# A change to a kernel

A Trainium2 kernel in raw Bass. Each change is traced through the code before it is run; then its result is given, and at the end why.

## The inputs

From the reference program:

~~~python
D_MODEL = 1024
BATCH = 1
SEQ = 256
DEPTH = 2
CHUNK = 64
N_MIXERS = 2
N_HEADS_A = 16
HEAD_DIM_A = D_MODEL // N_HEADS_A
LEFT_CHUNKS = 8
BAND = (LEFT_CHUNKS + 1) * CHUNK
REL_CLIP = 128
N_HEADS_B = 16
HEAD_DIM_B = D_MODEL // N_HEADS_B
SB_BLOCK = 128
D_FF = 2816
ALPHA = (2.0 * DEPTH) ** 0.25
BETA = (8.0 * DEPTH) ** -0.25
LN_EPS = 1e-5
N_A_LAYERS = (DEPTH + N_MIXERS - 1) // N_MIXERS
N_B_LAYERS = DEPTH // N_MIXERS
kernel_name = "hybrid_chunked_relbias_stickbreaking_macaron_deepnorm"
_drawn_inputs = setup_inputs
def setup_inputs(seed: int = 0) -> dict:
    key = jax.random.key(seed)
    ks = jax.random.split(key, 16)
    d_sc = D_MODEL ** -0.5
    f_sc = D_FF ** -0.5
    x = jax.random.normal(ks[0], (BATCH, SEQ, D_MODEL), jnp.float32)
    def qkv_weights(k, n):
        kq, kk, kv = jax.random.split(k, 3)
        wq = jax.random.normal(kq, (n, D_MODEL, D_MODEL), jnp.float32) * d_sc
        wk = jax.random.normal(kk, (n, D_MODEL, D_MODEL), jnp.float32) * d_sc
        wv = jax.random.normal(kv, (n, D_MODEL, D_MODEL), jnp.float32) * (d_sc * BETA)
        return jnp.concatenate([wq, wk, wv], axis=-1)
    w_qkv_a = qkv_weights(ks[1], N_A_LAYERS)
    w_o_a = jax.random.normal(ks[2], (N_A_LAYERS, D_MODEL, D_MODEL), jnp.float32) * (d_sc * BETA)
    rel_bias = jax.random.normal(ks[3], (2 * REL_CLIP + 1, N_HEADS_A), jnp.float32) * 0.5
    w_qkv_b = qkv_weights(ks[4], N_B_LAYERS)
    w_o_b = jax.random.normal(ks[5], (N_B_LAYERS, D_MODEL, D_MODEL), jnp.float32) * (d_sc * BETA)
    ffn_w_gate = jax.random.normal(ks[6], (DEPTH, 2, D_MODEL, D_FF), jnp.float32) * d_sc
    ffn_w_up = jax.random.normal(ks[7], (DEPTH, 2, D_MODEL, D_FF), jnp.float32) * d_sc
    ffn_w_down = jax.random.normal(ks[8], (DEPTH, 2, D_FF, D_MODEL), jnp.float32) * (f_sc * BETA)
    ln_g = 1.0 + 0.02 * jax.random.normal(ks[9], (DEPTH, 3, D_MODEL), jnp.float32)
    ln_b = 0.02 * jax.random.normal(ks[10], (DEPTH, 3, D_MODEL), jnp.float32)
    return {"x": x, "w_qkv_a": w_qkv_a, "w_o_a": w_o_a, "rel_bias": rel_bias,
            "w_qkv_b": w_qkv_b, "w_o_b": w_o_b, "ffn_w_gate": ffn_w_gate,
            "ffn_w_up": ffn_w_up, "ffn_w_down": ffn_w_down, "ln_g": ln_g, "ln_b": ln_b}
def setup_inputs(seed=0):
    import zlib
    import numpy as np
    out = dict(_drawn_inputs(seed))
    spreads = {}
    factors = {'rel_bias': 4.443}
    for name, (base, spread) in spreads.items():
        noise = np.random.default_rng([zlib.crc32(name.encode()), seed]).standard_normal(out[name].shape)
        drawn = base * np.exp(spread * noise) if base else spread * noise
        out[name] = __import__('jax').numpy.asarray(drawn.astype(out[name].dtype))
    for name, factor in factors.items():
        out[name] = (out[name] * factor).astype(out[name].dtype)
    return out
~~~

## The kernel

This version passes the check below. Parts that the changes do not touch are left out, as marked.

~~~python
from contextlib import ExitStack
import concourse.bass as bass
from concourse import mybir
F32 = mybir.dt.float32
F32R = mybir.dt.float32r
ALU = mybir.AluOpType
ACT = mybir.ActivationFunctionType
AX_X = mybir.AxisListType.X
P = 128
SEQ, D, FF, HEADS, HD = 256, 1024, 2816, 16, 64
DEPTH = 2
ROWS = SEQ // P
KD = D // P
KF = FF // P
HALF = D // 2
CHUNK_F = 256
CHUNKS = FF // CHUNK_F
CLIP = 128
ATT_CHUNK = 64
GROUP = 4
GROUPS = HEADS // GROUP
PAIRS = HEADS // 2
SCALE = HD ** -0.5
ALPHA = (2.0 * DEPTH) ** 0.25
EPS = 1e-5
MASKED = -1e30
EARLY = [(0, 0, 1), (0, 1, 2), (0, 2, 3), (0, 3, 4), (1, 0, 2), (1, 2, 4)]
WARM_UP = 10
FIRST_ROW = 2 * CHUNK_F + SEQ
FIRST_X = [(0, 1), (1, 2), (2, 3), (3, 4), (4, 6), (6, 8)]
TURN_BETWEEN = [(6, 0), (7, 1)]
TURN_BETWEEN_MIX = [(3, 0), (5, 1)]
HELD = 3
RAW = 4
SPLIT = 5
UNITS_FFN = 2 * CHUNKS + KF // 2
VPARTS = 2
UNITS_MIX = 2 * VPARTS + PAIRS + GROUPS
FFN_UNIT = [0, UNITS_FFN + UNITS_MIX, 2 * UNITS_FFN + UNITS_MIX, 3 * UNITS_FFN + 2 * UNITS_MIX]
MIX_UNIT = [UNITS_FFN, 3 * UNITS_FFN + UNITS_MIX]
UNITS = 4 * UNITS_FFN + 2 * UNITS_MIX
FFN_NORM = [0, 2, 3, 5]
MIX_NORM = [1, 4]
PIECES = [(0, 2), (2, 4), (4, 8)]
PARTS = len(PIECES)
NORMS = 3 * DEPTH
NORM_UNIT = [MIX_UNIT[0], FFN_UNIT[1], FFN_UNIT[2], MIX_UNIT[1], FFN_UNIT[3], UNITS]
NORM_SCALE = [(2 * ALPHA, 4 * EPS), (ALPHA, EPS), (2 * ALPHA, 4 * EPS)] * DEPTH
MIX_ORDER = [("v", 0, 0), ("v", 0, 1), ("qk", 0), ("v", 1, 0), ("qk", 1), ("v", 1, 1), ("qk", 2), ("qk", 3),
             ("qk", 4), ("qk", 5), ("o", 0), ("qk", 6), ("o", 1), ("qk", 7), ("o", 2), ("o", 3)]
RELEASED = [("v", 0, 0), ("v", 0, 1), ("qk", 0), ("qk", 1), ("qk", 2), ("qk", 3), ("qk", 4), ("v", 1, 0),
            ("qk", 5), ("v", 1, 1), ("qk", 6), ("qk", 7), ("o", 0), ("o", 1), ("o", 2), ("o", 3)]
FILL_FIRST = [("v", 0, (0, 1, 2, 3))]
FILL = [[("v", 0, (4, 5))], [("v", 0, (6, 7))], [("v", 1, (0, 1))], [("v", 1, (2, 3))], [("v", 1, (4, 5, 6, 7))],
        [("o", 0, 0, 0)], [("o", 1, 0, 0)],
        [("o", 0, 0, 1), ("o", 0, 1, 0), ("o", 0, 1, 1), ("o", 1, 0, 1), ("o", 2, 0, 0)]]
FILL_TURNED = [("o", 2, 0, 1)]
LAST_OUT = [("o", 1, 1, 0), ("o", 1, 1, 1), ("o", 2, 1, 0), ("o", 2, 1, 1), ("o", 3, 1, 0)]
V_COPIED = {1: 0, 4: 1}
FFN_SLOTS = [j % 4 for j in range(24)] + [4, 0, 1, 2, 3, 0, 4, 2, 3]
MIX_SLOTS = [0, 1, 4, 2, 3, 0, 4, 1, 3, 4, 1, 3, 2, 0, 3, 4]
SLOT = (FFN_SLOTS + MIX_SLOTS + FFN_SLOTS) * DEPTH
assert len(SLOT) == UNITS and len(FFN_SLOTS) == UNITS_FFN and len(MIX_SLOTS) == UNITS_MIX
assert sorted(RELEASED) == sorted(MIX_ORDER)
def mix_unit(m, *unit):
    return MIX_UNIT[m] + MIX_ORDER.index(unit)
def uses_done(n):
    for at in MIX_UNIT:
        if at <= n < at + UNITS_MIX:
            return at + RELEASED.index(MIX_ORDER[n - at]) + 1
    return n + 1
def former(n):
    return max((k for k in range(n) if SLOT[k] == SLOT[n]), default=None)
HI_EARLY = [7, 8, None, None, 12, 13, None, 16]
HI_LATE = [None, 9, 10, 11, None, 14, 15, 17]
LO_EARLY = [None, 8, None, None, 12, 13, None, 16]
LO_LATE = [7, 9, 10, 11, None, 14, 15, 17]
KEYS = 384
SPANS = [(256, 384), (0, 256)]
DIAG = 128
def build(nc, x_in, first_in, units, bias, ln_g, ln_b, table, out):
    with ExitStack() as ctx:
        def sb(name, shape, dt=F32):
            return ctx.enter_context(nc.sbuf_tensor(name, shape, dt))
        def sem(name):
            return ctx.enter_context(nc.semaphore(name))
# ... lines 87 to 93 left out
        hT_hi = sb("hT_hi", [P, KF, SEQ], F32R)
        hT_lo = sb("hT_lo", [P, KF, SEQ], F32R)
# ... lines 96 to 98 left out
        def in_hT(which, name, shape):
            size = 4 * shape[1] * shape[2]
            place[which] += size
            assert place[which] <= room[which]
            return nc.alloc_sbuf_tensor_at(name, shape, F32, offset=place[which] - size)
        first = nc.alloc_sbuf_tensor_at("first", [P, KD * FIRST_ROW], F32, offset=room[1] - 4 * KD * FIRST_ROW)
        qkT = [in_hT(0, f"qkT{p}", [P, 2, SEQ]) for p in range(2)]
        v = in_hT(0, "v", [P, ROWS, D])
        probs = [in_hT(1, f"probs{p}", [P, 2, KEYS]) for p in range(2)]
        stick = in_hT(1, "stick", [P, 2, KEYS])
        probsT = in_hT(1, "probsT", [P, 2, KEYS])
        gate_act = sb("gate_act", [P, ROWS, CHUNK_F])
        hidden = sb("hidden", [P, ROWS, CHUNK_F])
        both = sb("both", [P, 2, SEQ])
        hiddenT = sb("hiddenT", [P, SEQ])
        gain = sb("gain", [P, D])
        shift = sb("shift", [P, D])
        rel = [sb(f"rel{p}", [P, 2, 2 * P]) for p in range(2)]
        ident = sb("ident", [P, P])
        restart = sb("restart", [P, KEYS])
        stats = sb("stats", [P, 2, 6])
        mean_var = sb("mean_var", [P, 2])
        var_eps = sb("var_eps", [P, 1])
# ... lines 122 to 128 left out
        psum = ctx.enter_context(nc.psum_tensor("psum", [P, 8, 512], F32))
        GU = [[psum[:, 0, :], psum[:, 1, :]], [psum[:, 2, :], psum[:, 3, :]]]
        TILE = [psum[:, 2:4, :], psum[:, 0:2, :]]
        TURN = psum[:, 4, :]
        Y = [[psum[:, 5, :], psum[:, 6, :]], [psum[:, 7, :], psum[:, 3, :]]]
        def XT(piece):
            a, b = PIECES[piece]
            return psum[:, 4 + piece, 0:(b - a) * P]
        Y_MIX = [[psum[:, 7, :], psum[:, 2, :]], [psum[:, 3, :], psum[:, 1, :]]]
        QK = psum[:, 2:4, :]
        SCORES = [psum[:, 0:2, 0:KEYS], psum[:, 5:7, 0:KEYS]]
        HEADOUT = psum[:, 4, 0:SEQ]
        def V_ACC(part, r):
            return psum[:, r if part == 0 else 7, :]
        raw_loaded = [sem(f"raw_loaded{s}") for s in range(RAW)]
        hi_done, lo_done, unit_used = sem("hi_done"), sem("lo_done"), sem("unit_used")
        first_loaded = [sem(f"first_loaded{i}") for i in range(len(FIRST_X))]
        first_x_loaded = sem("first_x_loaded")
        early_hi, early_lo = sem("early_hi"), sem("early_lo")
        x_loaded = sem("x_loaded")
        norm_loaded = sem("norm_loaded")
# ... lines 150 to 164 left out
        probs_ready, probsT_psum, probsT_done = sem("probs_ready"), sem("probsT_psum"), sem("probsT_done")
        headout_done, headout_hi, headout_lo = sem("headout_done"), sem("headout_hi"), sem("headout_lo")
# ... lines 167 to 171 left out
        def as_gu(t):
            return t.rearrange("p (k n) -> p k n", k=KD // 2) if isinstance(t, bass.AP) else as_gu(t[:])
        def as_qkv(t):
            return t[:].rearrange("p (k n) -> p k n", k=KD)
        def as_rows(t):
            return t.rearrange("p (k n) -> p k n", k=2) if isinstance(t, bass.AP) else as_rows(t[:])
        def first_w(i):
            a, b = FIRST_X[i]
            return first[:, a * FIRST_ROW:a * FIRST_ROW + (b - a) * 2 * CHUNK_F].rearrange(
                "p (k n) -> p k n", k=b - a)
        def first_x(i):
            a, b = FIRST_X[i]
            return first[:, b * FIRST_ROW - (b - a) * SEQ:b * FIRST_ROW].rearrange("p (k n) -> p k n", k=b - a)
        def loads(n):
            return n // RAW + int(n % RAW >= 2)
        def steps(f, c, j):
            return c * 2 + (f * 2 * (CHUNKS - 1) + j + 1)
        def hT_count(f, c, j=1):
            return c * 2 + (f * (2 * CHUNKS - 1) + j + 1)
        def early_wait(eng, k, early, done):
            for i, (n, a, b) in enumerate(EARLY):
                if 4 * n + a == k and b < 4:
                    eng.wait_ge(early, sum(x[2] < 4 for x in EARLY[:i + 1]))
                elif 4 * n + a == k:
                    eng.wait_ge(done, n + 1)
        def wait_v(eng, m, part, r):
            if r == 0:
                eng.wait_ge(v_done, m * VPARTS + part + 1)
            else:
                eng.wait_ge(unit_used, uses_done(mix_unit(m, "v", part, 1)))
        @block.sync
        def _(sp):
            def slot_free(n):
                sp.wait_ge(lo_done, n - RAW + 1)
# ... lines 206 to 224 left out
            for r in range(ROWS):
                for half in range(2):
                    sp.wait_ge(x_ready, ((NORMS - 1) * ROWS + r) * PARTS + 2 + half)
                    rows, cols = slice(r * P, (r + 1) * P), slice(half * HALF, (half + 1) * HALF)
                    sp.dma_start(out[0, rows, cols], x[:, r, cols]).then_inc(stored, 16)
            sp.wait_ge(stored, 2 * 16 * ROWS)
        @block.tensor
        def _(pe):
            def unit_ready(n):
                pe.wait_ge(lo_done, n + 1)
            def transpose_x(t, r, pieces):
                for piece in pieces:
                    pe.wait_ge(x_ready, ((t - 1) * ROWS + r) * PARTS + piece + 1)
                    if r > 0:
                        pe.wait_ge(xT_lo_done, ROWS * PARTS * t + piece + 1)
                    a, b = PIECES[piece]
                    for k in range(a, b):
                        last = pe.transpose(XT(piece)[:, (k - a) * P:(k - a + 1) * P],
                                            x[:, r, k * P:(k + 1) * P], ident[:])
                    last.then_inc(xT_psum, 1)
            def xT_ready(t, r, k):
                for piece, (a, _) in enumerate(PIECES):
                    if a == k:
                        pe.wait_ge(xT_lo_done, (ROWS * t + r) * PARTS + piece + 1)
            def three(acc, st, mv, first, last):
                pe.matmul(acc, st[0], mv[0], start=first, stop=False)
                pe.matmul(acc, st[0], mv[1], start=False, stop=False)
                return pe.matmul(acc, st[1], mv[0], start=False, stop=last)
# ... lines 253 to 338 left out
            def ffn_matmul(f, t, finish):
# ... lines 340 to 342 left out
                else:
                    gate_up(0, 0, 0, n0, False, t, TURN_BETWEEN).then_inc(gu_done, 1)
                    transpose_x(t, 1, (2,))
                    gate_up(1, 0, 0, n0, True, t).then_inc(unit_used, 1)
                chunk_tiles(f, 1, 1, n0 + 2, (lambda: turn_hidden((f * CHUNKS + 1) * ROWS)) if f > 0 else None)
                with pe.Fori(1, CHUNKS // 2) as i:
# ... lines 349 to 362 left out
                for r in range(ROWS):
                    for half in range(2):
# ... lines 365 to 372 left out
                        if not (r == 1 and half == 1):
                            last.then_inc(y_done, 1)
            def v_block(m, part, r, ks, t=None, between=()):
                for k in ks:
                    kh, kk = divmod(k, 4)
                    n = mix_unit(m, "v", part, kh)
                    if r == 0 and kk == 0:
                        unit_ready(n)
                    if (part, r, k) == (1, 1, 0):
                        pe.wait_ge(v_copied, m * 4 + 3)
                    for at, piece in between:
                        if at == k:
                            transpose_x(t, 1, (piece,))
                    if t is not None:
                        xT_ready(t, r, k)
                    rows = slice(r * P, (r + 1) * P)
                    last = three(V_ACC(part, r), (xT_hi[:, k, rows], xT_lo[:, k, rows]),
                                 (as_gu(w_hi[SLOT[n]])[:, kk, :], as_gu(w_lo[SLOT[n]])[:, kk, :]),
                                 k == 0, k == KD - 1)
                    if r == 1 and kk == 3:
                        last.then_inc(unit_used, 1)
                    elif k == KD - 1:
                        last.then_inc(v_done, 1)
            def qk_block(m, pp):
                n = mix_unit(m, "qk", pp)
                hi, lo = as_qkv(w_hi[SLOT[n]]), as_qkv(w_lo[SLOT[n]])
                unit_ready(n)
                if pp > 0:
                    pe.wait_ge(qk_ready, m * PAIRS + pp)
                for k in range(KD):
                    for which in range(2):
                        pe.matmul(QK[:, which, :], hi[:, k, which * P:(which + 1) * P], xT[:, k, :, :],
                                  start=k == 0, stop=False)
                    for which in range(2):
                        last = pe.matmul(QK[:, which, 0:SEQ], lo[:, k, which * P:(which + 1) * P], xT[:, k, 0, :],
                                         start=False, stop=k == KD - 1)
                last.then_inc(unit_used, 1)
            def out_half(m, g, r, half, kks=(0, 1)):
                n = mix_unit(m, "o", g)
                if (r, half) == (0, 0):
                    unit_ready(n)
                if (g, r, half) == (0, 0, 0):
                    pe.wait_ge(v_copied, m * 4 + 4)
                if (g, r, half) == (0, 1, 1):
                    pe.wait_ge(probsT_done, (m + 1) * PAIRS - 1)
                last = half_block(r, half, g, n, GROUPS,
                                  lambda kk: pe.wait_ge(headout_lo, m * PAIRS + 2 * g + kk + 1), Y_MIX, kks)
                if kks == (0,):
                    return
                if (r, half) == (1, 1):
                    last.then_inc(unit_used, 1)
                elif g == GROUPS - 1:
                    last.then_inc(y_done, 1)
            def scores(m, pp):
                pe.wait_ge(qk_ready, m * PAIRS + pp + 1)
                if pp == 0:
                    pe.wait_ge(v_copied, m * 4 + 2)
                else:
                    pe.wait_ge(probsT_done, m * PAIRS + pp - 1)
                q, k = qkT[pp % 2][:, 0, :], qkT[pp % 2][:, 1, :]
                for r, (a, b) in enumerate(SPANS):
                    for h in range(2):
                        part = slice(h * HD, (h + 1) * HD)
                        last = pe.matmul(SCORES[pp % 2][:, h, a:b], q[part, r * P:(r + 1) * P], k[part, 0:b - a],
                                         start=True, stop=True)
                last.then_inc(scores_done, 1)
            def turn_probs(m, pp):
                pe.wait_ge(probs_ready, m * PAIRS + pp + 1)
                pr = probs[pp % 2]
                for h in range(2):
                    for to, at in ((0, 2 * P), (P, 0), (2 * P, P)):
                        last = pe.transpose(SCORES[pp % 2][:, h, to:to + P], pr[:, h, at:at + P], ident[:])
                last.then_inc(probsT_psum, 1)
            def head_out(m, pp):
                pe.wait_ge(probsT_done, m * PAIRS + pp + 1)
                if m * PAIRS + pp > 0:
                    pe.wait_ge(headout_lo, m * PAIRS + pp)
                if pp == GROUPS:
                    pe.wait_ge(v_copied, m * 4 + 4)
                for h in range(2):
                    acc = HEADOUT[h * HD:(h + 1) * HD, :]
                    cols = slice((2 * pp + h) * HD, (2 * pp + h + 1) * HD)
                    pe.matmul(acc, v[:, 0, cols], probsT[:, h, 0:2 * P], start=True, stop=False)
                    last = pe.matmul(acc[:, P:2 * P], v[:, 1, cols], probsT[:, h, 2 * P:3 * P],
                                     start=False, stop=True)
                last.then_inc(headout_done, 1)
            def fill(m, todo):
                if todo[0] == "v":
                    v_block(m, 1, todo[1], todo[2])
                else:
                    out_half(m, *todo[1:])
            def mixer_matmul(m, t, finish):
                v_block(m, 0, 0, range(KD), t, TURN_BETWEEN)
                transpose_x(t, 1, (2,))
                v_block(m, 0, 1, range(KD), t)
                qk_block(m, 0)
                for todo in FILL_FIRST:
                    fill(m, todo)
                scores(m, 0)
                for pp in range(PAIRS):
                    if pp + 1 < PAIRS:
                        qk_block(m, pp + 1)
                    for todo in FILL[pp]:
                        fill(m, todo)
                    if pp > 0:
                        head_out(m, pp - 1)
                    if pp + 1 < PAIRS:
                        scores(m, pp + 1)
                    turn_probs(m, pp)
                for todo in FILL_TURNED:
                    fill(m, todo)
                head_out(m, PAIRS - 1)
                for kk in range(2):
                    for half in range(2):
                        out_half(m, GROUPS - 1, 0, half, kks=(kk,))
                for todo in LAST_OUT:
                    fill(m, todo)
                finish((0, 1))
                out_half(m, GROUPS - 1, 1, 1)
                finish((2,))
            pe.wait_ge(zeroed, 1)
            for _ in range(WARM_UP):
# ... lines 495 to 503 left out
        def _(act):
            def load_table(function):
                act.activation(unread[:], power[:], function)
            def hi_part(n, raw_slot, count, slot, before):
                act.wait_ge(raw_loaded[raw_slot], count * 32)
                if before is not None:
                    act.wait_ge(unit_used, before)
                act.activation(w_hi[slot][:], raw[raw_slot][:], ACT.Copy).then_inc(hi_done, 1)
            def hi_unit(n):
                if n < UNITS:
                    before = former(n)
                    hi_part(n, n % RAW, loads(n), SLOT[n], None if before is None else uses_done(before))
            def hi_early(i):
                n, a, b = EARLY[i]
                act.wait_ge(first_loaded[i], 16)
                act.activation(as_gu(w_hi[n])[:, a:b, :], first_w(i),
                               ACT.Copy).then_inc(early_hi if b < 4 else hi_done, 1)
            def silu_first(f, r):
                if r == 0:
# ... lines 523 to 526 left out
            def hT_hi_first(f):
                act.wait_ge(hT_psum, f)
                act.activation(hT_hi[:, 0:2, :], TURN.rearrange("p (k n) -> p k n", k=2),
                               ACT.Copy).then_inc(hT_hi_done, 1)
            def small_copy(f, c, j):
                if j == 0:
                    act.wait_ge(gu_done, c + (f * CHUNKS + 1))
                else:
                    act.wait_ge(unit_used, c * 2 + (FFN_UNIT[f] + 2))
                act.activation(both[:], TILE[j][:, :, SEQ:], ACT.Copy).then_inc(small_copied, 1)
            def silu_tile(f, c, j):
                act.wait_ge(summed, steps(f, c, j))
                act.activation(gate_act[:, 0, :], both[:, 0, :], ACT.Silu).then_inc(silu_done, 1)
            def hT_hi_tile(f, c, j):
                act.wait_ge(hidden_done, c * 2 + (f * CHUNKS * ROWS + j + 1))
                act.activation(hT_hi[:, bass.ds(c * 2 + j, 1), :], hiddenT[:].rearrange("p (k n) -> p k n", k=1),
                               ACT.Copy).then_inc(hT_hi_done, 1)
            def xT_hi_part(t, r, pieces=range(PARTS)):
                for piece in pieces:
                    a, b = PIECES[piece]
                    act.wait_ge(xT_psum, (ROWS * (t - 1) + r) * PARTS + piece + 1)
                    act.activation(xT_hi[:, a:b, r * P:(r + 1) * P],
                                   XT(piece).rearrange("p (k n) -> p k n", n=P), ACT.Copy).then_inc(xT_hi_done, 1)
            def ffn_scalar(f, t):
                n0 = FFN_UNIT[f]
# ... lines 552 to 587 left out
                for d in range(3, KF // 2 + 2):
                    hi_unit(n0 + d)
            def copy_v(m, part, r):
                wait_v(act, m, part, r)
                act.activation(v[:, r, part * HALF:(part + 1) * HALF], V_ACC(part, r), ACT.Copy).then_inc(v_copied, 1)
            def qk_copy(m, pp):
                act.wait_ge(unit_used, uses_done(mix_unit(m, "qk", pp)))
                if m * PAIRS + pp > 0:
                    act.wait_ge(qk_ready, m * PAIRS + pp)
                act.activation(both[:], QK[:, :, SEQ:], ACT.Copy).then_inc(qk_copied, 1)
            def exps(m, pp):
                par = pp % 2
                for h in range(2):
                    for r, (a, b) in enumerate(SPANS):
                        j = 2 * h + r
                        act.wait_ge(biased_done, 4 * pp + j + 1)
                        act.activation(probs[par][:, h, a:b], probs[par][:, h, a:b], ACT.Exp,
                                       bias=neg_top[:, par, j:j + 1], scale=-1.0,
                                       accum_out=total[:, par, j:j + 1]).then_inc(exp_done, 1)
            def sigmoids(m, pp):
                act.wait_ge(scores_done, m * PAIRS + pp + 1)
                if pp >= 1:
                    act.wait_ge(probs_ready, m * PAIRS + pp)
                act.activation(stick[:], SCORES[pp % 2], ACT.Sigmoid, scale=-SCALE).then_inc(sigmoid_done, 1)
                if pp >= 2:
                    act.wait_ge(probsT_psum, m * PAIRS + pp - 1)
                act.activation(probs[pp % 2][:], SCORES[pp % 2], ACT.Sigmoid, scale=SCALE).then_inc(sigmoid_done, 1)
            def probsT_copy(m, pp):
                act.wait_ge(probsT_psum, m * PAIRS + pp + 1)
                if m * PAIRS + pp > 0:
                    act.wait_ge(headout_done, m * PAIRS + pp)
                act.activation(probsT[:], SCORES[pp % 2], ACT.Copy).then_inc(probsT_done, 1)
            def headout_hi_part(m, pp):
                act.wait_ge(headout_done, m * PAIRS + pp + 1)
                act.activation(hT_hi[:, pp, :], HEADOUT, ACT.Copy).then_inc(headout_hi, 1)
            def mixer_scalar(m, t):
                n0 = MIX_UNIT[m]
                weights = exps if m % 2 == 0 else sigmoids
                hi_unit(n0 + 2)
                xT_hi_part(t, 1)
                copy_v(m, 0, 0)
                hi_unit(n0 + 3)
                load_table(ACT.Exp if m % 2 == 0 else ACT.Sigmoid)
                copy_v(m, 0, 1)
                hi_unit(n0 + 4)
                hi_unit(n0 + 5)
                qk_copy(m, 0)
                hi_unit(n0 + 6)
                for pp in range(PAIRS):
                    if m % 2 == 0 and pp > 0:
                        probsT_copy(m, pp - 1)
                    weights(m, pp)
                    if m % 2 == 1 and pp > 0:
                        probsT_copy(m, pp - 1)
                    if HI_EARLY[pp]:
                        hi_unit(n0 + HI_EARLY[pp])
                    if pp + 1 < PAIRS:
                        qk_copy(m, pp + 1)
                    if HI_LATE[pp]:
                        hi_unit(n0 + HI_LATE[pp])
                    if pp in V_COPIED:
                        copy_v(m, 1, V_COPIED[pp])
                    if pp > 0:
                        headout_hi_part(m, pp - 1)
                probsT_copy(m, PAIRS - 1)
                headout_hi_part(m, PAIRS - 1)
                load_table(ACT.Silu)
            def xT_first(piece):
                a, b = FIRST_X[piece]
                if piece == 0:
                    act.wait_ge(first_x_loaded, 16)
                else:
                    act.wait_ge(first_loaded[piece], 16)
                act.activation(xT_hi[:, a:b, :], first_x(piece), ACT.Copy).then_inc(xT_hi_done, 1)
            act.dma_start(first[:, 2 * CHUNK_F:FIRST_ROW], first_in[0:P, 2 * CHUNK_F:]).then_inc(first_x_loaded, 16)
            act.wait_ge(const_ready, 1)
# ... lines 664 to 676 left out
        def _(dve):
            def lo_part(n, raw_slot, slot):
                dve.wait_ge(hi_done, n + 1)
                dve.tensor_tensor(w_lo[slot][:], raw[raw_slot][:], w_hi[slot][:], ALU.subtract).then_inc(lo_done, 1)
            def lo_unit(n):
                if n < UNITS:
                    lo_part(n, n % RAW, SLOT[n])
            def lo_early(i):
                n, a, b = EARLY[i]
                early_wait(dve, 4 * n + a, early_hi, hi_done)
                dve.tensor_tensor(as_gu(w_lo[n])[:, a:b, :], first_w(i), as_gu(w_hi[n])[:, a:b, :],
                                  ALU.subtract).then_inc(early_lo if b < 4 else lo_done, 1)
            def hidden_rows(f, r):
                dve.wait_ge(silu_done, f * CHUNKS * ROWS + r + 1)
                dve.tensor_tensor(hidden[:, r, :], GU[0][r][:, CHUNK_F:], gate_act[:, r, :],
                                  ALU.mult).then_inc(hidden_done, 1)
            def hT_lo_first(f):
                dve.wait_ge(hT_hi_done, hT_count(f, 0))
                dve.tensor_tensor(hT_lo[:, 0:2, :], TURN.rearrange("p (k n) -> p k n", k=2),
                                  hT_hi[:, 0:2, :], ALU.subtract).then_inc(hT_lo_done, 1)
            def add_small(f, c, j):
                dve.wait_ge(small_copied, steps(f, c, j))
                dve.tensor_tensor(both[:], TILE[j][:, :, 0:SEQ], both[:], ALU.add).then_inc(summed, 1)
            def hidden_tile(f, c, j):
                dve.wait_ge(silu_done, c * 2 + (f * CHUNKS * ROWS + j + 1))
                dve.tensor_tensor(hiddenT[:], both[:, 1, :], gate_act[:, 0, :], ALU.mult).then_inc(hidden_done, 1)
            def hT_lo_tile(f, c, j):
                dve.wait_ge(hT_hi_done, hT_count(f, c, j))
                at = bass.ds(c * 2 + j, 1)
                dve.tensor_tensor(hT_lo[:, at, :], hiddenT[:].rearrange("p (k n) -> p k n", k=1), hT_hi[:, at, :],
                                  ALU.subtract).then_inc(hT_lo_done, 1)
            def xT_lo_part(t, r, pieces=range(PARTS)):
                for piece in pieces:
# ... lines 710 to 712 left out
                    dve.tensor_tensor(xT_lo[dst], XT(piece).rearrange("p (k n) -> p k n", n=P), xT_hi[dst],
                                      ALU.subtract).then_inc(xT_lo_done, 1)
            def norm(l, r, split_too=False):
                scale, eps = NORM_SCALE[l]
                at = ROWS * l + r
                if at == 0:
                    dve.wait_ge(x_loaded, 16)
                halves = [slice(half * HALF, (half + 1) * HALF) for half in range(2)]
                for half, cols in enumerate(halves):
                    if r == 1 and half == 1:
                        dve.wait_ge(unit_used, NORM_UNIT[l])
                    else:
                        dve.wait_ge(y_done, 3 * l + 2 * r + half + 1)
                    dve.scalar_tensor_tensor(x[:, r, cols], x[:, r, cols], scale,
                                             (Y_MIX if l in MIX_NORM else Y)[r][half],
                                             ALU.mult, ALU.add).then_inc(resid_done, 1)
                    dve.wait_ge(resid_done, 2 * at + half + 1)
                    dve.bn_stats(stats[:, half, :], x[:, r, cols]).then_inc(stats_done, 1)
                    if split_too and half == (1 if l in MIX_NORM else 0):
                        xT_lo_part(l + 1, 0, (2,))
                dve.wait_ge(stats_done, 2 * at + 2)
                dve.bn_aggr(mean_var[:], stats[:].rearrange("p a b -> p (a b)")).then_inc(mean_done, 1)
                dve.wait_ge(mean_done, at + 1)
                dve.tensor_scalar(var_eps[:], mean_var[:, 1:2], eps, None, ALU.add).then_inc(eps_done, 1)
                dve.wait_ge(norm_loaded, 32 * (l + 1))
                pieces = [slice(a * P, b * P) for a, b in PIECES]
                def gained(piece):
                    cols = pieces[piece]
                    dve.scalar_tensor_tensor(x[:, r, cols], x[:, r, cols], mean_var[:, 0:1], gain[:, cols],
                                             ALU.subtract, ALU.mult).then_inc(gained_done, 1)
                def finished(piece):
                    cols = pieces[piece]
                    if piece == 0:
                        dve.wait_ge(rstd_done, at + 1)
                    dve.wait_ge(gained_done, PARTS * at + piece + 1)
                    dve.scalar_tensor_tensor(x[:, r, cols], x[:, r, cols], rstd[:, 0:1], shift[:, cols],
                                             ALU.mult, ALU.add).then_inc(x_ready, 1)
                gained(0)
                gained(1)
                finished(0)
                finished(1)
                gained(2)
                if split_too:
                    xT_lo_part(l + 1, r, (0,))
                finished(2)
                if split_too:
                    xT_lo_part(l + 1, r, (1, 2))
            def ffn_vector(f, t):
# ... lines 761 to 798 left out
                norm(FFN_NORM[f], 0)
            def soften(m, pp):
                par = pp % 2
                dve.wait_ge(scores_done, m * PAIRS + pp + 1)
                dve.wait_ge(rel_loaded[par], 32 * (pp // 2 + 1))
                if pp >= 2:
                    dve.wait_ge(probsT_psum, pp - 1)
                    dve.wait_ge(exp_done, 4 * (pp - 1))
                for h in range(2):
                    for r, (a, b) in enumerate(SPANS):
                        j = 2 * h + r
                        dve.tensor_tensor_reduce(probs[par][:, h, a:b], SCORES[par][:, h, a:b],
                                                 rel[par][:, h, 0:b - a][:, ::-1], -SCALE, 3.0e38, ALU.add, ALU.min,
                                                 neg_top[:, par, j:j + 1]).then_inc(biased_done, 1)
            def normalise(m, pp):
                par = pp % 2
                dve.wait_ge(exp_done, 4 * (pp + 1))
                dve.reciprocal(inv_total[:, par, :], total[:, par, :]).then_inc(inv_done, 1)
                dve.wait_ge(inv_done, pp + 1)
                for h in range(2):
                    for r, (a, b) in enumerate(SPANS):
                        j = 2 * h + r
                        last = dve.tensor_scalar(probs[par][:, h, a:b], probs[par][:, h, a:b],
                                                 inv_total[:, par, j:j + 1], None, ALU.mult)
                last.then_inc(probs_ready, 1)
# ... lines 824 to 828 left out
            def break_sticks(m, pp):
                dve.wait_ge(masked_done, 2 * pp + 2)
                dve.wait_ge(stick_done, 2 * pp + 2)
                dve.tensor_tensor(probs[pp % 2][:, :, 0:KEYS - 1], probs[pp % 2][:, :, 0:KEYS - 1],
                                  stick[:, :, 1:KEYS], ALU.mult).then_inc(probs_ready, 1)
            def qk_add(m, pp):
                dve.wait_ge(qk_copied, m * PAIRS + pp + 1)
                if pp >= 2:
                    dve.wait_ge(scores_done, m * PAIRS + pp - 1)
                dve.tensor_tensor(qkT[pp % 2][:], QK[:, :, 0:SEQ], both[:], ALU.add).then_inc(qk_ready, 1)
            def headout_lo_part(m, pp):
                dve.wait_ge(headout_hi, m * PAIRS + pp + 1)
                dve.tensor_tensor(hT_lo[:, pp, :], HEADOUT, hT_hi[:, pp, :],
                                  ALU.subtract).then_inc(headout_lo, 1)
            def mixer_vector(m, t):
                n0 = MIX_UNIT[m]
                norm(t - 1, 1, split_too=True)
                for n in range(n0 + 2, n0 + 6):
                    lo_unit(n)
                qk_add(m, 0)
                lo_unit(n0 + 6)
                for pp in range(PAIRS):
                    if m % 2 == 0:
                        soften(m, pp)
                        normalise(m, pp)
                    else:
                        sticks(m, pp)
                        break_sticks(m, pp)
                    if LO_EARLY[pp]:
                        lo_unit(n0 + LO_EARLY[pp])
                    if pp + 1 < PAIRS:
                        qk_add(m, pp + 1)
                        if LO_LATE[pp]:
                            lo_unit(n0 + LO_LATE[pp])
                    if pp > 0:
                        headout_lo_part(m, pp - 1)
                lo_unit(n0 + LO_LATE[PAIRS - 1])
                headout_lo_part(m, PAIRS - 1)
                norm(t, 0)
            def xT_first(piece):
                a, b = FIRST_X[piece]
                dve.wait_ge(xT_hi_done, piece + 1)
                dve.tensor_tensor(xT_lo[:, a:b, :], first_x(piece), xT_hi[:, a:b, :],
                                  ALU.subtract).then_inc(xT_lo_done, 1)
            dve.memset(hiddenT[:], 0.0).then_inc(zeroed, 1)
            for i in range(len(EARLY)):
                xT_first(i)
                lo_early(i)
            for m in range(DEPTH):
# ... lines 878 to 886 left out
        def _(pool):
            def load_norm(l):
                for dst, src in ((gain, ln_g), (shift, ln_b)):
                    row = src[l // 3, l % 3:l % 3 + 1, :]
                    pool.dma_start(dst[:], row.to_broadcast([P, D])).then_inc(norm_loaded, 16)
            def norm(l, r):
                at = ROWS * l + r
                pool.wait_ge(eps_done, at + 1)
                pool.tensor_tensor(rstd[:], var_eps[:], power[:], ALU.pow).then_inc(rstd_done, 1)
            def load_rel(pp):
# ... lines 897 to 922 left out
            for l in range(NORMS):
# ... lines 924 to 932 left out
                if l == 3:
                    for pp in range(PAIRS):
                        for k, (t, fill) in enumerate(((stick, 1.0), (probs[pp % 2], 0.0))):
                            pool.wait_ge(sigmoid_done, 2 * pp + k + 1)
                            d = t[:, :, DIAG:].rearrange("p h (b n) -> p h b n", b=2)
                            pool.affine_select(d, d, pattern=[[0, 2], [0, 2], [-1, P]], compare_op=ALU.is_gt,
                                               fill=fill, base=0, channel_multiplier=1).then_inc(masked_done, 1)
def kernel(x, w_qkv_a, w_o_a, rel_bias, w_qkv_b, w_o_b, ffn_w_gate, ffn_w_up, ffn_w_down, ln_g, ln_b):
    import numpy as np
    import concourse.bacc as bacc
    from concourse.bass_utils import run_bass_kernel_spmd
    def gate_up(f):
        w = np.stack([ffn_w_gate[f // 2, f % 2], ffn_w_up[f // 2, f % 2]])
        w = w.reshape(2, 2, KD // 2, P, CHUNKS, CHUNK_F)
        return w.transpose(4, 1, 3, 2, 0, 5).reshape(2 * CHUNKS, P, 2048)
    def rows(w):
        return w.reshape(-1, 2, P, D).transpose(0, 2, 1, 3).reshape(-1, P, 2048)
    def mixer(m):
        w, w_o = ((w_qkv_a, w_o_a), (w_qkv_b, w_o_b))[m]
        w = w[0].reshape(KD, P, 3, D)
        groups = rows(w_o[0])
        made = []
        for unit in MIX_ORDER:
            if unit[0] == "v":
                cols = slice(unit[1] * HALF, (unit[1] + 1) * HALF)
                made.append(w[4 * unit[2]:4 * unit[2] + 4, :, 2, cols].transpose(1, 0, 2).reshape(P, 2048))
            elif unit[0] == "qk":
                cols = slice(unit[1] * P, (unit[1] + 1) * P)
                made.append(w[:, :, 0:2, cols].transpose(1, 0, 2, 3).reshape(P, 2048))
            else:
                made.append(groups[unit[1]])
        return np.stack(made)
    def ffn(f):
        return np.concatenate([gate_up(f), rows(ffn_w_down[f // 2, f % 2])])
# ... lines 967 to 974 left out
    t = {name[3:]: nc.dram_tensor(name, a.shape, F32, kind="ExternalInput").ap() for name, a in arrays.items()}
    table = nc.dram_tensor("bias_by_distance", (HEADS, 3 * P), F32, kind="Internal").ap()
    out = nc.dram_tensor("out", (1, SEQ, D), F32, kind="ExternalOutput").ap()
# ... lines 978 to 980 left out
~~~

## The check

Each version is built for the chip and then run in the instruction-level simulator with its race detector on. The run must end, and the outputs must be finite and agree with the reference within bounds. A version can fail by a data race, a semaphore race, a deadlock, NaN or inf, wrong values, a read of memory that it has not written, or a refusal by the build. The simulator fills memory that was never written with NaN and refuses most reads of bytes that still belong to an earlier tile.

## Change 1, to the kernel above

~~~diff
--- before.py
+++ after.py
@@ -46,8 +46,11 @@
 NORMS = 3 * DEPTH
 NORM_UNIT = [MIX_UNIT[0], FFN_UNIT[1], FFN_UNIT[2], MIX_UNIT[1], FFN_UNIT[3], UNITS]
 NORM_SCALE = [(2 * ALPHA, 4 * EPS), (ALPHA, EPS), (2 * ALPHA, 4 * EPS)] * DEPTH
-MIX_ORDER = [("v", 0, 0), ("v", 0, 1), ("qk", 0), ("v", 1, 0), ("qk", 1), ("v", 1, 1), ("qk", 2), ("qk", 3),
-             ("qk", 4), ("qk", 5), ("o", 0), ("qk", 6), ("o", 1), ("qk", 7), ("o", 2), ("o", 3)]
+MIX_ORDERS = [
+    [("v", 0, 0), ("v", 0, 1), ("qk", 0), ("v", 1, 0), ("qk", 1), ("qk", 2), ("v", 1, 1), ("qk", 3),
+     ("qk", 4), ("qk", 5), ("qk", 6), ("qk", 7), ("o", 0), ("o", 1), ("o", 2), ("o", 3)],
+    [("v", 0, 0), ("v", 0, 1), ("qk", 0), ("v", 1, 0), ("qk", 1), ("v", 1, 1), ("qk", 2), ("qk", 3),
+     ("qk", 4), ("qk", 5), ("o", 0), ("qk", 6), ("o", 1), ("qk", 7), ("o", 2), ("o", 3)]]
 RELEASED = [("v", 0, 0), ("v", 0, 1), ("qk", 0), ("qk", 1), ("qk", 2), ("qk", 3), ("qk", 4), ("v", 1, 0),
             ("qk", 5), ("v", 1, 1), ("qk", 6), ("qk", 7), ("o", 0), ("o", 1), ("o", 2), ("o", 3)]
 FILL_FIRST = [("v", 0, (0, 1, 2, 3))]
@@ -55,19 +58,24 @@
         [("o", 0, 0, 0)], [("o", 1, 0, 0)],
         [("o", 0, 0, 1), ("o", 0, 1, 0), ("o", 0, 1, 1), ("o", 1, 0, 1), ("o", 2, 0, 0)]]
 FILL_TURNED = [("o", 2, 0, 1)]
+BEFORE_PAIRS = [[("v", 0, (0, 1))], [("v", 0, (2, 3))]]
+BETWEEN_QK = [[("v", 0, (4, 5, 6, 7))], [("v", 1, (3, 4))], [("o", 0, 0, 0)]]
+BEHIND_TURN = [[("v", 1, (0, 1, 2))], [("v", 1, (5, 6, 7))], [("o", 1, 0, 0)]]
+LAST_PAIRS = [[("o", 0, 0, 1), ("o", 0, 1, 0), ("o", 1, 0, 1), ("o", 2, 0, 0)], [("o", 2, 0, 1)], [("o", 0, 1, 1)]]
 LAST_OUT = [("o", 1, 1, 0), ("o", 1, 1, 1), ("o", 2, 1, 0), ("o", 2, 1, 1), ("o", 3, 1, 0)]
 V_COPIED = {1: 0, 4: 1}
 FFN_SLOTS = [j % 4 for j in range(24)] + [4, 0, 1, 2, 3, 0, 4, 2, 3]
-MIX_SLOTS = [0, 1, 4, 2, 3, 0, 4, 1, 3, 4, 1, 3, 2, 0, 3, 4]
-SLOT = (FFN_SLOTS + MIX_SLOTS + FFN_SLOTS) * DEPTH
-assert len(SLOT) == UNITS and len(FFN_SLOTS) == UNITS_FFN and len(MIX_SLOTS) == UNITS_MIX
-assert sorted(RELEASED) == sorted(MIX_ORDER)
+DOUBLE = (0,)
+MIX_SLOTS = [[0, 1, 4, 2, 3, 0, 3, 4, 1, 0, 4, 0, 1, 2, 3, 4], [0, 1, 4, 2, 3, 0, 4, 1, 3, 4, 1, 3, 2, 0, 3, 4]]
+SLOT = [slot for m in range(DEPTH) for part in (FFN_SLOTS, MIX_SLOTS[m], FFN_SLOTS) for slot in part]
+assert len(SLOT) == UNITS and len(FFN_SLOTS) == UNITS_FFN
+assert all(sorted(RELEASED) == sorted(order) and len(order) == UNITS_MIX for order in MIX_ORDERS)
 def mix_unit(m, *unit):
-    return MIX_UNIT[m] + MIX_ORDER.index(unit)
+    return MIX_UNIT[m] + MIX_ORDERS[m].index(unit)
 def uses_done(n):
-    for at in MIX_UNIT:
+    for m, at in enumerate(MIX_UNIT):
         if at <= n < at + UNITS_MIX:
-            return at + RELEASED.index(MIX_ORDER[n - at]) + 1
+            return at + RELEASED.index(MIX_ORDERS[m][n - at]) + 1
     return n + 1
 def former(n):
     return max((k for k in range(n) if SLOT[k] == SLOT[n]), default=None)
@@ -107,8 +115,11 @@
         probs = [in_hT(1, f"probs{p}", [P, 2, KEYS]) for p in range(2)]
         stick = in_hT(1, "stick", [P, 2, KEYS])
         probsT = in_hT(1, "probsT", [P, 2, KEYS])
+        gate_at = nc.sbuf_base
         gate_act = sb("gate_act", [P, ROWS, CHUNK_F])
         hidden = sb("hidden", [P, ROWS, CHUNK_F])
+        assert nc.sbuf_base - gate_at >= 4 * 2 * KEYS
+        probsT = [probsT, nc.alloc_sbuf_tensor_at("probsT1", [P, 2, KEYS], F32, offset=gate_at)]
         both = sb("both", [P, 2, SEQ])
         hiddenT = sb("hiddenT", [P, SEQ])
         gain = sb("gain", [P, D])
@@ -137,7 +148,8 @@
         Y_MIX = [[psum[:, 7, :], psum[:, 2, :]], [psum[:, 3, :], psum[:, 1, :]]]
         QK = psum[:, 2:4, :]
         SCORES = [psum[:, 0:2, 0:KEYS], psum[:, 5:7, 0:KEYS]]
-        HEADOUT = psum[:, 4, 0:SEQ]
+        HEADOUTS = psum[:, 4, :].rearrange("p (k n) -> p k n", k=2)
+        HEADOUT = [psum[:, 4, p * SEQ:(p + 1) * SEQ] for p in range(2)]
         def V_ACC(part, r):
             return psum[:, r if part == 0 else 7, :]
         raw_loaded = [sem(f"raw_loaded{s}") for s in range(RAW)]
@@ -445,15 +457,15 @@
                 last.then_inc(probsT_psum, 1)
             def head_out(m, pp):
                 pe.wait_ge(probsT_done, m * PAIRS + pp + 1)
-                if m * PAIRS + pp > 0:
+                if m * PAIRS + pp > 0 and not (m in DOUBLE and pp % 2 == 1):
                     pe.wait_ge(headout_lo, m * PAIRS + pp)
                 if pp == GROUPS:
                     pe.wait_ge(v_copied, m * 4 + 4)
                 for h in range(2):
-                    acc = HEADOUT[h * HD:(h + 1) * HD, :]
+                    acc = HEADOUT[pp % 2][h * HD:(h + 1) * HD, :]
                     cols = slice((2 * pp + h) * HD, (2 * pp + h + 1) * HD)
-                    pe.matmul(acc, v[:, 0, cols], probsT[:, h, 0:2 * P], start=True, stop=False)
-                    last = pe.matmul(acc[:, P:2 * P], v[:, 1, cols], probsT[:, h, 2 * P:3 * P],
+                    pe.matmul(acc, v[:, 0, cols], probsT[pp % 2][:, h, 0:2 * P], start=True, stop=False)
+                    last = pe.matmul(acc[:, P:2 * P], v[:, 1, cols], probsT[pp % 2][:, h, 2 * P:3 * P],
                                      start=False, stop=True)
                 last.then_inc(headout_done, 1)
             def fill(m, todo):
@@ -461,10 +473,7 @@
                     v_block(m, 1, todo[1], todo[2])
                 else:
                     out_half(m, *todo[1:])
-            def mixer_matmul(m, t, finish):
-                v_block(m, 0, 0, range(KD), t, TURN_BETWEEN)
-                transpose_x(t, 1, (2,))
-                v_block(m, 0, 1, range(KD), t)
+            def pairs_by_one(m):
                 qk_block(m, 0)
                 for todo in FILL_FIRST:
                     fill(m, todo)
@@ -482,6 +491,41 @@
                 for todo in FILL_TURNED:
                     fill(m, todo)
                 head_out(m, PAIRS - 1)
+            def pairs_by_two(m):
+                for pp in range(2):
+                    qk_block(m, pp)
+                    for todo in BEFORE_PAIRS[pp]:
+                        fill(m, todo)
+                for pp in range(2):
+                    scores(m, pp)
+                for c in range(PAIRS // 2 - 1):
+                    qk_block(m, 2 * c + 2)
+                    for todo in BETWEEN_QK[c]:
+                        fill(m, todo)
+                    qk_block(m, 2 * c + 3)
+                    for pp in (2 * c, 2 * c + 1):
+                        turn_probs(m, pp)
+                    for todo in BEHIND_TURN[c]:
+                        fill(m, todo)
+                    for pp in (2 * c, 2 * c + 1):
+                        head_out(m, pp)
+                    for pp in (2 * c + 2, 2 * c + 3):
+                        scores(m, pp)
+                for todo in LAST_PAIRS[0]:
+                    fill(m, todo)
+                turn_probs(m, PAIRS - 2)
+                for todo in LAST_PAIRS[1]:
+                    fill(m, todo)
+                turn_probs(m, PAIRS - 1)
+                for todo in LAST_PAIRS[2]:
+                    fill(m, todo)
+                for pp in (PAIRS - 2, PAIRS - 1):
+                    head_out(m, pp)
+            def mixer_matmul(m, t, finish):
+                v_block(m, 0, 0, range(KD), t, TURN_BETWEEN)
+                transpose_x(t, 1, (2,))
+                v_block(m, 0, 1, range(KD), t)
+                (pairs_by_two if m in DOUBLE else pairs_by_one)(m)
                 for kk in range(2):
                     for half in range(2):
                         out_half(m, GROUPS - 1, 0, half, kks=(kk,))
@@ -614,21 +658,17 @@
                 act.activation(probs[pp % 2][:], SCORES[pp % 2], ACT.Sigmoid, scale=SCALE).then_inc(sigmoid_done, 1)
             def probsT_copy(m, pp):
                 act.wait_ge(probsT_psum, m * PAIRS + pp + 1)
-                if m * PAIRS + pp > 0:
-                    act.wait_ge(headout_done, m * PAIRS + pp)
-                act.activation(probsT[:], SCORES[pp % 2], ACT.Copy).then_inc(probsT_done, 1)
+                if m * PAIRS + pp > 1:
+                    act.wait_ge(headout_done, m * PAIRS + pp - 1)
+                act.activation(probsT[pp % 2][:], SCORES[pp % 2], ACT.Copy).then_inc(probsT_done, 1)
+            def headout_hi_two(m, pp):
+                act.wait_ge(headout_done, m * PAIRS + pp + 2)
+                act.activation(hT_hi[:, pp:pp + 2, :], HEADOUTS, ACT.Copy).then_inc(headout_hi, 2)
             def headout_hi_part(m, pp):
                 act.wait_ge(headout_done, m * PAIRS + pp + 1)
-                act.activation(hT_hi[:, pp, :], HEADOUT, ACT.Copy).then_inc(headout_hi, 1)
-            def mixer_scalar(m, t):
-                n0 = MIX_UNIT[m]
+                act.activation(hT_hi[:, pp, :], HEADOUT[pp % 2], ACT.Copy).then_inc(headout_hi, 1)
+            def weights_by_one(m, n0):
                 weights = exps if m % 2 == 0 else sigmoids
-                hi_unit(n0 + 2)
-                xT_hi_part(t, 1)
-                copy_v(m, 0, 0)
-                hi_unit(n0 + 3)
-                load_table(ACT.Exp if m % 2 == 0 else ACT.Sigmoid)
-                copy_v(m, 0, 1)
                 hi_unit(n0 + 4)
                 hi_unit(n0 + 5)
                 qk_copy(m, 0)
@@ -651,6 +691,60 @@
                         headout_hi_part(m, pp - 1)
                 probsT_copy(m, PAIRS - 1)
                 headout_hi_part(m, PAIRS - 1)
+            def weights_by_two(m, n0):
+                hi_unit(n0 + 4)
+                hi_unit(n0 + 5)
+                qk_copy(m, 0)
+                qk_copy(m, 1)
+                hi_unit(n0 + 6)
+                hi_unit(n0 + 7)
+                exps(m, 0)
+                qk_copy(m, 2)
+                exps(m, 1)
+                hi_unit(n0 + 8)
+                copy_v(m, 1, 0)
+                hi_unit(n0 + 9)
+                qk_copy(m, 3)
+                probsT_copy(m, 0)
+                probsT_copy(m, 1)
+                hi_unit(n0 + 10)
+                headout_hi_two(m, 0)
+                exps(m, 2)
+                qk_copy(m, 4)
+                exps(m, 3)
+                qk_copy(m, 5)
+                probsT_copy(m, 2)
+                probsT_copy(m, 3)
+                copy_v(m, 1, 1)
+                hi_unit(n0 + 11)
+                hi_unit(n0 + 12)
+                headout_hi_two(m, 2)
+                exps(m, 4)
+                qk_copy(m, 6)
+                exps(m, 5)
+                hi_unit(n0 + 13)
+                hi_unit(n0 + 14)
+                qk_copy(m, 7)
+                probsT_copy(m, 4)
+                probsT_copy(m, 5)
+                hi_unit(n0 + 15)
+                headout_hi_two(m, 4)
+                exps(m, 6)
+                exps(m, 7)
+                probsT_copy(m, 6)
+                probsT_copy(m, 7)
+                hi_unit(n0 + 16)
+                headout_hi_two(m, 6)
+                hi_unit(n0 + 17)
+            def mixer_scalar(m, t):
+                n0 = MIX_UNIT[m]
+                hi_unit(n0 + 2)
+                xT_hi_part(t, 1)
+                copy_v(m, 0, 0)
+                hi_unit(n0 + 3)
+                load_table(ACT.Exp if m % 2 == 0 else ACT.Sigmoid)
+                copy_v(m, 0, 1)
+                (weights_by_two if m in DOUBLE else weights_by_one)(m, n0)
                 load_table(ACT.Silu)
             def xT_first(piece):
                 a, b = FIRST_X[piece]
@@ -836,15 +930,15 @@
                 if pp >= 2:
                     dve.wait_ge(scores_done, m * PAIRS + pp - 1)
                 dve.tensor_tensor(qkT[pp % 2][:], QK[:, :, 0:SEQ], both[:], ALU.add).then_inc(qk_ready, 1)
+            def headout_lo_two(m, pp):
+                dve.wait_ge(headout_hi, m * PAIRS + pp + 2)
+                dve.tensor_tensor(hT_lo[:, pp:pp + 2, :], HEADOUTS, hT_hi[:, pp:pp + 2, :],
+                                  ALU.subtract).then_inc(headout_lo, 2)
             def headout_lo_part(m, pp):
                 dve.wait_ge(headout_hi, m * PAIRS + pp + 1)
-                dve.tensor_tensor(hT_lo[:, pp, :], HEADOUT, hT_hi[:, pp, :],
+                dve.tensor_tensor(hT_lo[:, pp, :], HEADOUT[pp % 2], hT_hi[:, pp, :],
                                   ALU.subtract).then_inc(headout_lo, 1)
-            def mixer_vector(m, t):
-                n0 = MIX_UNIT[m]
-                norm(t - 1, 1, split_too=True)
-                for n in range(n0 + 2, n0 + 6):
-                    lo_unit(n)
+            def pairs_by_one(m, n0):
                 qk_add(m, 0)
                 lo_unit(n0 + 6)
                 for pp in range(PAIRS):
@@ -864,7 +958,55 @@
                         headout_lo_part(m, pp - 1)
                 lo_unit(n0 + LO_LATE[PAIRS - 1])
                 headout_lo_part(m, PAIRS - 1)
+            def pairs_by_two(m, n0):
+                qk_add(m, 0)
+                qk_add(m, 1)
+                lo_unit(n0 + 6)
+                soften(m, 0)
+                soften(m, 1)
+                lo_unit(n0 + 7)
+                qk_add(m, 2)
+                normalise(m, 0)
+                normalise(m, 1)
+                lo_unit(n0 + 8)
+                lo_unit(n0 + 9)
+                qk_add(m, 3)
+                lo_unit(n0 + 10)
+                headout_lo_two(m, 0)
+                soften(m, 2)
+                soften(m, 3)
+                qk_add(m, 4)
+                normalise(m, 2)
+                normalise(m, 3)
+                qk_add(m, 5)
+                lo_unit(n0 + 11)
+                lo_unit(n0 + 12)
+                headout_lo_two(m, 2)
+                soften(m, 4)
+                soften(m, 5)
+                qk_add(m, 6)
+                normalise(m, 4)
+                normalise(m, 5)
+                lo_unit(n0 + 13)
+                qk_add(m, 7)
+                lo_unit(n0 + 14)
+                soften(m, 6)
+                headout_lo_two(m, 4)
+                soften(m, 7)
+                normalise(m, 6)
+                normalise(m, 7)
+                lo_unit(n0 + 15)
+                headout_lo_two(m, 6)
+                lo_unit(n0 + 16)
+            def mixer_vector(m, t):
+                n0 = MIX_UNIT[m]
+                norm(t - 1, 1, split_too=True)
+                for n in range(n0 + 2, n0 + 6):
+                    lo_unit(n)
+                (pairs_by_two if m in DOUBLE else pairs_by_one)(m, n0)
                 norm(t, 0)
+                if m in DOUBLE:
+                    lo_unit(n0 + 17)
             def xT_first(piece):
                 a, b = FIRST_X[piece]
                 dve.wait_ge(xT_hi_done, piece + 1)
@@ -952,7 +1094,7 @@
         w = w[0].reshape(KD, P, 3, D)
         groups = rows(w_o[0])
         made = []
-        for unit in MIX_ORDER:
+        for unit in MIX_ORDERS[m]:
             if unit[0] == "v":
                 cols = slice(unit[1] * HALF, (unit[1] + 1) * HALF)
                 made.append(w[4 * unit[2]:4 * unit[2] + 4, :, 2, cols].transpose(1, 0, 2).reshape(P, 2048))
~~~

### Trace

1. The hunks, in order.
- `MIX_ORDERS`: one unit order per mixer; m=0 is reordered.
- Fill lists, `MIX_SLOTS[0]`, `SLOT`, `mix_unit`, `uses_done`: the slot ring and the release counts on `unit_used`.
- `probsT` becomes a pair; `probsT1` sits at `gate_at`, over `gate_act`/`hidden`.
- `HEADOUT` becomes two halves of PSUM bank 4; `HEADOUTS` spans both.
- `head_out`: parity indices, and one wait on `headout_lo` dropped.
- PE `pairs_by_two`: new issue order for m=0.
- ACT `probsT_copy`, `headout_hi_two`, `weights_by_two`.
- DVE `headout_lo_two`, `pairs_by_two`, and `lo_unit(n0 + 17)` moved behind `norm(t, 0)`.
- Host `mixer(m)` packs by `MIX_ORDERS[m]`.
- Partly left out: blocks, ffn_matmul, ffn_scalar, ffn_vector, half_block, kernel, load_rel, load_unit, sticks, xT_lo_part, turn_hidden. No finding is drawn from those lines.

2. Does `unit_used` still rise in `RELEASED` order for m=0? PE issues v00, v01, qk0, qk1, qk2, qk3 (v part 1 has only r=0 so far), and then row 1 k=0..2. At c=1 come qk4, row 1 k=3 (releases v10), k=4, qk5, and k=5..7 (releases v11). At c=2 come qk6 and qk7. `("o", 0, 1, 1)` in `LAST_PAIRS[2]` gives o0, then `LAST_OUT` gives o1 and o2, and the final half gives o3. That is `RELEASED` exactly.

3. Slots for m=0, as indices from n0: 0:0, 1:1, 2:4, 3:2, 4:3, 5:0, 6:3, 7:4, 8:1, 9:0, 10:4, 11:0, 12:1, 13:2, 14:3, 15:4, then FFN 16:0, 17:1. Former users and their release counts: 5 after v00 (1), 6 after qk1 (4), 7 after qk0 (3), 8 after v01 (2), 9 after qk2 (5), 10 after qk3 (6), 11 after qk5 (9), 12 after qk4 (7), 13 after v10 (8), 14 after v11 (10), 15 after qk6 (11), 16 after qk7 (12), 17 after o0 (13). `hi_part` waits for each through `uses_done(before)`. DVE's write of `w_lo` follows `hi_done`, so it inherits the wait.

4. Can the first trips deadlock? PE qk1 needs `qk_ready` 1; ACT `qk_copy(0)` and DVE `qk_add(0)` come first. `hi_unit(n0+6)` needs release 4, met by qk1. PE reaches scores 0 and 1 with `qk_ready` 2, and `probsT_done` 0 is trivial. DVE: soften 0, soften 1, lo7, `qk_add(2)`. ACT: exps 0, `qk_copy(2)`, exps 1. PE qk2 uses index 5, split by the loop up to n0+5, and waits `qk_ready` 2. `normalise(0)` follows `exp_done` 4 and `normalise(1)` follows 8; neither ACT block waits on them.
PE v row 0 k=4..7 needs lo6, which is issued. `copy_v(m,1,0)` waits `v_done` 2, which that block gives. qk3 needs lo7 and `qk_ready` 3, both issued ahead of anything that depends on qk3. `hi_unit(n0+10)` follows both `probsT_copy` calls, whose turns sit behind qk3; DVE does lo8, lo9 and `qk_add(3)` before lo10. No cycle.

5. Middle trip, c=1. qk4 needs lo8, qk5 needs lo9 and `qk_ready` 5. DVE `qk_add(4)` precedes normalise 2 and 3. ACT `qk_copy(5)` waits release 9, reached after `v` k=3. `copy_v(m,1,1)` waits release 10, behind turns 2 and 3; those need `probs_ready` 4, given before. `head_out(2)` needs `headout_lo` 2, issued before soften 2. scores 4 and 5 need `qk_ready` 5 and 6, and `probsT_done` 3 and 4. All are issued earlier.

6. Last trip. qk6 needs lo10, o0 needs lo12 and `v_copied` 4, qk7 needs lo11. o1 needs lo13 and `headout_lo` 4. `qk_add(7)` needs release 12, given by qk7. `head_out(4)` waits `headout_lo` 4. DVE `soften(m,6)` waits `scores_done` 7, which PE issues after `head_out(5)`, and PE has no need of `headout_lo` 6 before it. `("o",2,0,0)` needs 6 and lo14; `headout_lo_two(4)` supplies 6 without waiting on that output block. `hi_unit(n0+17)` needs release 13, given before `LAST_OUT`. It closes.

7. Raw ring: load n waits `lo_done` ≥ n-3. For 14 that is n0+11, that is lo10 done; for 15 lo11, 16 lo12, 17 lo13. Each precedes the loaded unit's lo on the DVE list. Does deferring lo17 behind `norm(t,0)` block it? That norm waits on `y_done` for row 0 of o3, needing only lo15 and `headout_lo` 8; `headout_lo_two(m,6)` comes earlier. Printed lines show no loop.

8. Bank 4: could PE write it while ACT or DVE reads? Odd pp in m=0 skips the wait, but `headout_hi_two` waits `headout_done` pp+2, so no reader starts before the odd half has finished; the next even pp waits `headout_lo` pp, and `headout_lo_two` adds 2 only after reading. The `start=True` of the odd group clears the written bits of the bank on its quadrants; the Trainium skill's PSUM page says the bits are cleared and not data, and the even group has already finished, so nothing later adds to it. For m=1 every pp keeps its wait.

9. Other banks. QK (2, 3) is reused by o(0,0,1) and o(0,1,0) only after `scores(m,7)` waited `qk_ready` 8. Bank 1 for o(0,1,1) waits `probsT_done` 7, after the copy of pair 6. Bank 7 waits `v_copied` 3 and then 4. SCORES[par] is overwritten by scores(pp) after `probsT_done` pp-1, exactly the copy of pair pp-2.

10. `probsT` reuse: copy(pp) waits `headout_done` m*8+pp-1, the count of head_out(pp-2). At m=1, pp=0 it waits 7, which is (0,6); pp=1 waits 8, which is (0,7). Right parity each time.

11. `probsT1` is 3072 B over 2048+2048 B: all of `gate_act` and half of `hidden`. Before it, DVE's reads of `gate_act` and PE's reads of `hidden` precede the `probs_ready` → `turn_probs` → `probsT_psum` chain. After it, ACT's `headout_hi_two` or `headout_hi_part` waits for the last head_out before `gate_act` is written again, and DVE's write of `hidden` follows `silu_done`. Ordered.

12. Softmax scratch: two softens now run before a normalise, but `neg_top`, `total`, `inv_total` and `probs` are all by parity; soften(2) waits `probsT_psum` 1 and `exp_done` 4. `both` is guarded by `qk_ready` in `qk_copy`. `qkT[par]` is guarded by `scores_done` pp-1.

13. Legality: `HEADOUTS` is [P,2,256] in one bank, against matching `hT_hi[:, pp:pp+2, :]`; DVE takes one PSUM input. The increments of 2: the Trainium skill's overview says compute semaphores step by 1. Whether the builder refuses 2 is not settled by any printed line; arithmetically each 2 only lands after both halves, so thresholds such as 7 hold. `nc.sbuf_base` is likewise not shown elsewhere. Both remain residual risks.

14. Weighing: no ordering, count or slot fault was found. The riskiest new access is PE's unguarded odd-half write into bank 4, closed by `act.wait_ge(headout_done, m * PAIRS + pp + 2)` and the even-pair wait on `headout_lo`. What remains is refusal over increments of 2 or a cycle in unseen lines. The forecast is a pass.

Verdict before the run: it passes the check (chance of passing: 83 in 100).

### Result

The version passed the check. It also gave the right result on a Trainium2 chip.

## Why change 1 passed

A near version failed with a data race:

~~~text
PsumBankConflict: PSUM bank conflict (core 0): Activation READ(psum) and the earlier PE WRITE(psum) both use PSUM bank 4, partitions 0-31, and nothing orders them: the earlier instruction is PE instruction #1229 and engine Activation is only synchronized with PE instructions through #1227.
Prior Instruction I-1524 :  PE Matmult out=[dt.float32@psum_set+2432:[[4096, 64], [1, 128]]] in=[dt.float32@probsT1_57_set+256:[[768, 128], [1, 128]], dt.float32@v_52_set+1152:[[2048, 128], [1, 64]]] start_tensor_calc=False stop_tensor_calc=True tile_size=(128, 64) tile_position=(0, 0) 
[cut]
~~~

From that version to this one (the hunks that bear on the fault; 5 others are left out):

~~~diff
--- before.py
+++ after.py
@@ -149,4 +149,5 @@
         QK = psum[:, 2:4, :]
         SCORES = [psum[:, 0:2, 0:KEYS], psum[:, 5:7, 0:KEYS]]
+        HEADOUTS = psum[:, 4, :].rearrange("p (k n) -> p k n", k=2)
         HEADOUT = [psum[:, 4, p * SEQ:(p + 1) * SEQ] for p in range(2)]
         def V_ACC(part, r):
@@ -457,6 +458,6 @@
             def head_out(m, pp):
                 pe.wait_ge(probsT_done, m * PAIRS + pp + 1)
-                if m * PAIRS + pp > 1:
-                    pe.wait_ge(headout_lo, m * PAIRS + pp - 1)
+                if m * PAIRS + pp > 0 and not (m in DOUBLE and pp % 2 == 1):
+                    pe.wait_ge(headout_lo, m * PAIRS + pp)
                 if pp == GROUPS:
                     pe.wait_ge(v_copied, m * 4 + 4)
@@ -661,4 +662,7 @@
                     act.wait_ge(headout_done, m * PAIRS + pp - 1)
                 act.activation(probsT[pp % 2][:], SCORES[pp % 2], ACT.Copy).then_inc(probsT_done, 1)
+            def headout_hi_two(m, pp):
+                act.wait_ge(headout_done, m * PAIRS + pp + 2)
+                act.activation(hT_hi[:, pp:pp + 2, :], HEADOUTS, ACT.Copy).then_inc(headout_hi, 2)
             def headout_hi_part(m, pp):
                 act.wait_ge(headout_done, m * PAIRS + pp + 1)
@@ -705,6 +709,5 @@
                 probsT_copy(m, 1)
                 hi_unit(n0 + 10)
-                headout_hi_part(m, 0)
-                headout_hi_part(m, 1)
+                headout_hi_two(m, 0)
                 exps(m, 2)
                 qk_copy(m, 4)
@@ -931,4 +931,8 @@
                     dve.wait_ge(scores_done, m * PAIRS + pp - 1)
                 dve.tensor_tensor(qkT[pp % 2][:], QK[:, :, 0:SEQ], both[:], ALU.add).then_inc(qk_ready, 1)
+            def headout_lo_two(m, pp):
+                dve.wait_ge(headout_hi, m * PAIRS + pp + 2)
+                dve.tensor_tensor(hT_lo[:, pp:pp + 2, :], HEADOUTS, hT_hi[:, pp:pp + 2, :],
+                                  ALU.subtract).then_inc(headout_lo, 2)
             def headout_lo_part(m, pp):
                 dve.wait_ge(headout_hi, m * PAIRS + pp + 1)
@@ -969,6 +973,5 @@
                 qk_add(m, 3)
                 lo_unit(n0 + 10)
-                headout_lo_part(m, 0)
-                headout_lo_part(m, 1)
+                headout_lo_two(m, 0)
                 soften(m, 2)
                 soften(m, 3)
~~~

The easiest place to break is PSUM bank 4, which both halves of `HEADOUT` share. PE issues `head_out(m, 0)` and `head_out(m, 1)` back to back, and the odd one has no wait on `headout_lo` when m is in `DOUBLE`. What keeps that write alone in the bank is `act.wait_ge(headout_done, m * PAIRS + pp + 2)` in `headout_hi_two`: ACT reads only after both halves are written. DVE waits for `headout_hi` at pp + 2, and the next even `head_out` waits for `headout_lo` at `m * PAIRS + pp`.

The near version had ACT call `headout_hi_part(m, 0)`, which waits for `headout_done` at pp + 1, after the first half only. Its `head_out` waited only for `headout_lo` at `m * PAIRS + pp - 1`, and for m = 0, pp = 1 not at all.

The named PE write starts at 2432 = 2048 + 256 + 128: bank 4, second half, columns from P. Its operands, `probsT1` and `v` at 1152 = 1024 + 128, make it the second matmul of `head_out` for pp = 1, h = 0. The ACT read is likely `headout_hi_part(m, 0)`, since the message does not name that instruction.

The rule comes from the message (same bank and partitions, nothing orders them) and the Trainium skill's PSUM page: guard by bank and quadrant, not by address.

The trace in hindsight. The forecast was right. Step 8 decided it: it named the odd `head_out` without a wait, the joint read behind `headout_done` at pp + 2, and the even wait on `headout_lo`. The slot and release table of step 3, the `RELEASED` order of step 2 and the parity counts of step 10 recount correctly. Step 13's doubts are settled: the build accepts `.then_inc(headout_hi, 2)` and `nc.sbuf_base`, and the version also ran correctly on the chip, although the skill's overview says compute semaphores step by 1. Steps 7 and 11 lean partly on left-out feed-forward and load lines, for lo17's neighbours and for the users of `gate_act` and `hidden`.

To carry over. When a PSUM accumulator is doubled by splitting one bank into two column halves, check that no engine reads one half while PE may still write the other; either wait for both halves before reading or keep the wait between them.
